# Three transformer layers with attention, delta-rule mixing and gated feed-forward

A Trainium2 kernel in raw Bass, and a series of changes to it. Each change is traced through the code, then its result is given.

The kernel runs six stages in turn: two calls of `mixer`, one of `third`, and an `ffn` after each, with the residual stream `x` in SBUF. Weights arrive slot by slot in the order of `plan()`: sync loads a slot into `raw`, and scalar and vector split it into a high part in `wh` and a low part in `wl`. Tensor accumulates three products per block into PSUM banks. Python generators in `hiq` and `loq`, advanced by `pump()`, interleave normalisation, attention and the delta-rule solve with these matmuls. Each operation goes to an engine queue with explicit semaphore tokens, the `done_` counters and the DMA semaphores, and tables such as `pt_free`, `g_free` and `use_tok` say when a bank or buffer may be reused.

## The inputs

The reference program's inputs, by name, type and shape:

~~~text
x: float32 [1, 256, 1024]
attn_norm: float32 [2, 1024]
a_w_qkv: float32 [1, 1024, 9216]
a_q_norm: float32 [1, 3, 64]
a_k_norm: float32 [1, 3, 64]
a_w_o: float32 [1, 1024, 1024]
b_w_qkv: float32 [1, 1024, 3072]
b_q_norm: float32 [1, 64]
b_k_norm: float32 [1, 64]
b_w_o: float32 [1, 1024, 1024]
ffn_norm: float32 [2, 1024]
ffn_w_up: float32 [2, 1024, 5632]
ffn_conv_w: float32 [2, 3, 5632]
ffn_conv_b: float32 [2, 5632]
ffn_w_down: float32 [2, 2816, 1024]
attn_norm_2: float32 [1, 1024]
w_in_2: float32 [1, 1024, 4872]
dn_conv_2: float32 [1, 4, 1536]
dn_a_log_2: float32 [1, 4]
dn_dt_bias_2: float32 [1, 4]
dn_out_norm_2: float32 [1, 128]
swa_q_norm_2: float32 [1, 64]
swa_k_norm_2: float32 [1, 64]
swa_sinks_2: float32 [1, 8]
rel_bias_2: float32 [32, 8]
w_branch_dn_2: float32 [1, 512, 1024]
w_branch_swa_2: float32 [1, 512, 1024]
w_out_2: float32 [1, 1024, 1024]
ffn_norm_2: float32 [1, 1024]
w_gate_2: float32 [1, 1024, 2816]
w_up_2: float32 [1, 1024, 2816]
w_down_2: float32 [1, 2816, 1024]
~~~

## The kernel

This version passes the check below. Parts that the changes do not touch are left out, as marked.

~~~python
from collections import deque
from contextlib import ExitStack
import numpy as np
import concourse.bass as bass
from concourse import mybir
F32 = mybir.dt.float32
F32R = mybir.dt.float32r
ALU = mybir.AluOpType
ACT = mybir.ActivationFunctionType
AX = mybir.AxisListType
P = 128
S = 256
D = 1024
FF = 2816
EPS = 1e-6
NEG = -1.0e30
BIG = 3.0e38
SCALE = 0.125
RAW, RING = 3, 3
DILATED = ((128, 1), (512, 4), (2048, 16))
DN0, Z0, BA0, SQ0, SK0, SV0, GT0 = 0, 1536, 2048, 2056, 2568, 2696, 2824
def r(a, b):
    return np.arange(a, b)
def cat(*a):
    return np.concatenate(a)
def qk_units(ng):
    return (((0, 0), (1, 0)), ((2, 0), (2, 1)), ((0, 1), (1, 1))) if ng == 3 else (((0, 0), (0, 1)),)
def plan():
    out = []
    def unit(name, layer, cols):
        for k in (0, 4):
            out.append((name, layer, list(range(k, k + 4)), cols))
    def wide(name, layer, n):
        for k in range(0, n, 2):
            out.append((name, layer, [k, k + 1], r(0, D)))
    def ffn(up, layer, off_gate, off_val, down):
        for i in range(13):
            if i < 11:
                g = r(256 * i, 256 * i + 256)
                if isinstance(up, tuple):
                    for k in (0, 4):
                        out.append((up, layer, list(range(k, k + 4)), g))
                else:
                    unit(up, layer, cat(g + off_gate, g + off_val))
            if i > 1:
                out.append((down, layer, [2 * i - 4, 2 * i - 3], r(0, D)))
    def qk(name, ng, hg):
        for blocks in qk_units(ng):
            unit(name, 0, cat(*[r(0, P) + 1024 * (ng * s + g) + 256 * hg + P * pr for g, pr in blocks for s in range(2)]))
    for half in range(2):
        for g in range(3):
            unit("a_w_qkv", 0, r(0, 512) + 6144 + 1024 * g + 512 * half)
        for hg in (2 * half, 2 * half + 1):
            qk("a_w_qkv", 3, hg)
    wide("a_w_o", 0, 8)
    ffn("ffn_w_up", 0, 0, FF, "ffn_w_down")
    for half in range(2):
        unit("b_w_qkv", 0, r(0, 512) + 2048 + 512 * half)
        for hg in (2 * half, 2 * half + 1):
            qk("b_w_qkv", 1, hg)
    wide("b_w_o", 0, 8)
    ffn("ffn_w_up", 1, 0, FF, "ffn_w_down")
    unit("w_in_2", 0, cat(r(BA0, BA0 + 8), r(SK0, SK0 + 256)))
    pairs = cat(*[cat(r(64 * h, 64 * h + 64), r(64 * h + 256, 64 * h + 320)) for h in range(4)])
    unit("w_in_2", 0, pairs + SQ0)
    for i in range(3):
        unit("w_in_2", 0, r(0, 512) + DN0 + 512 * i)
    unit("w_in_2", 0, r(Z0, Z0 + 512))
    for i in range(4):
        unit("w_in_2", 0, r(0, 512) + GT0 + 512 * i)
    wide("w_branch_swa_2", 0, 4)
    wide("w_branch_dn_2", 0, 4)
    wide("w_out_2", 0, 8)
    ffn(("w_gate_2", "w_up_2"), 0, 0, 0, "w_down_2")
    return out
class Table:
    def __init__(self):
        self.at, self.n = {}, 0
    def add(self, name, n):
        self.at[name] = (self.n, n)
        self.n += n
def tables():
    keep, a, b, c = Table(), Table(), Table(), Table()
    keep.add("ident", 128)
    for name in ("an0", "an1", "fn0", "fn1", "an2", "fn2"):
        keep.add(name, 8)
    keep.add("cw0", 176)
    keep.add("cw1", 176)
    keep.add("dnw", 48)
    keep.add("mhalf", 16)
    a.add("cos", 32)
    a.add("sin", 32)
    a.add("gain", 384)
    a.add("m0", 384)
    a.add("m1", 768)
    b.add("cos", 32)
    b.add("sin", 32)
    b.add("gain", 128)
    b.add("m0", 128)
    b.add("m1", 256)
    c.add("gq", 64)
    c.add("gk", 64)
    c.add("gout", 128)
    c.add("alog", 4)
    c.add("dtb", 4)
    c.add("sink", 8)
    c.add("relb", 8)
    c.add("cum", 128)
    c.add("blk", 128)
    c.add("sel", 256)
    c.add("strict", 128)
    c.add("lev", 768)
    c.add("lev0t", 128)
    return {"keep": keep, "a": a, "b": b, "c": c}
def constants():
# ... lines 116 to 123 left out
    def add(ok):
        return np.where(ok, 0.0, NEG).astype(f)
# ... lines 126 to 130 left out
    for n in range(6):
        b = 1 << n
        lev.append((i[None, :] // (2 * b) == i[:, None] // (2 * b)) & (i[None, :] % (2 * b) >= b) & (i[:, None] % (2 * b) < b))
    x = np.arange(384)
    sd = 255 - x
# ... lines 136 to 141 left out
    return {
        "ident": np.eye(P, dtype=f),
        "cos": rope_c.astype(f), "sin": rope_s.astype(f),
        "am0": np.concatenate([m[:P, :P] for m in dil], 1), "am1": np.concatenate([m[P:] for m in dil], 1),
        "bm0": causal[:P, :P], "bm1": causal[P:],
        "cum": (same & (i[:, None] <= i[None, :])).astype(f),
        "blk": same.astype(f),
        "sel": np.concatenate([np.repeat((i[:, None] // 64 == c), P, 1) for c in range(2)], 1).astype(f),
        "strict": (same & (i[:, None] > i[None, :])).astype(f),
        "lev": np.concatenate(lev, 1).astype(f), "lev0t": lev[0].T.astype(f),
        "onehot": np.ascontiguousarray(onehot),
    }
STOP = 6
def build(nc, dram, out):
    slots = plan()
    tabs = tables()
    with ExitStack() as ctx:
        def sb(name, shape, dt=F32):
            return ctx.enter_context(nc.sbuf_tensor(name, shape, dt))
        ENG = ("sync", "tensor", "vector", "scalar", "gpsimd")
        queue = {e: [] for e in ENG}
        count = {e: 0 for e in ENG}
        seen = {e: {} for e in ENG}
        done = {e: ctx.enter_context(nc.semaphore("done_" + e)) for e in ENG}
        handle = dict(tensor=nc.tensor, vector=nc.vector, scalar=nc.scalar, gpsimd=nc.gpsimd, sync=nc.sync)
        def op(e, fn, waits=(), inc=True):
            for s, v, name in waits:
                if seen[e].get(name, 0) < v:
                    seen[e][name] = v
                    queue[e].append(lambda h=handle[e], s=s, v=v: h.wait_ge(s, v))
# ... lines 172 to 178 left out
        def dma(e, dst, src, sem, waits=()):
            if sem not in dmas:
                dmas[sem] = [ctx.enter_context(nc.semaphore("dma_" + sem)), 0]
            dmas[sem][1] += 16
            s, v = dmas[sem]
            for w, wv, name in waits:
                if seen[e].get(name, 0) < wv:
                    seen[e][name] = wv
                    queue[e].append(lambda h=handle[e], w=w, wv=wv: h.wait_ge(w, wv))
            queue[e].append(lambda: handle[e].dma_start(dst, src).then_inc(s, 16))
            return (s, v, "dma_" + sem)
        def V(fn, *w):
            return op("vector", fn, w)
        def A(fn, *w):
            return op("scalar", fn, w)
        def G(fn, *w):
            return op("gpsimd", fn, w)
        def MM(o, l, rh, start, stop, *w, inc=False):
            return op("tensor", lambda e: e.matmul(o, l, rh, start=start, stop=stop, skip_group_check=True), w, inc)
        def TR(o, i, idn, *w, inc=False):
            return op("tensor", lambda e: e.transpose(o, i, idn), w, inc)
        x = sb("x", [P, 2, D])
        XH, XL = sb("XH", [P, 8, S], F32R), sb("XL", [P, 8, S], F32R)
        HH, HL = sb("HH", [P, 8, S], F32R), sb("HL", [P, 8, S], F32R)
# ... lines 203 to 207 left out
        NAR = 23300
        arena = sb("arena", [P, NAR])
        ps = ctx.enter_context(nc.psum_tensor("ps", [P, 4096], F32))
        bank = [ps[:, 512 * i:512 * i + 512] for i in range(8)]
        scr = nc.dram_tensor("scr", (P * 8 * 384,), F32).ap()
        def kt(name):
            o, n = tabs["keep"].at[name]
            return keep[:, o:o + n]
        ident = kt("ident")
        used = [0]
        def ar(n):
            o = used[0]
            used[0] += n
            assert used[0] <= NAR, used
            return arena[:, o:o + n]
        def bc(ap, shape):
            return ap.to_broadcast(shape)
        raw_tok, hi_tok, lo_tok, use_tok = {}, {}, {}, {}
        def width(n):
            _, _, ks, cols = slots[n]
            c = len(cols) * (2 if isinstance(slots[n][0], tuple) else 1)
            return len(ks), c
        def load(n):
            if n >= len(slots):
                return
            k, c = width(n)
            w = (hi_tok[n - RAW], lo_tok[n - RAW]) if n >= RAW else ()
            raw_tok[n] = dma("sync", raw[n % RAW][:, 0:k * c], dram["w"][n, :, 0:k * c], f"raw{n % RAW}", w)
        def split(n):
            if n >= len(slots):
                return
            k, c = width(n)
            a, h, l = raw[n % RAW][:, 0:k * c], wh[n % RING][:, 0:k * c], wl[n % RING][:, 0:k * c]
            free = (use_tok[n - RING],) if n >= RING else ()
            m = k * c // 2
            sides = (slice(0, m), slice(m, 2 * m))
            th = {}
            def high(i):
                o = sides[i]
                th[i] = A(lambda e: e.activation(h[:, o], a[:, o], ACT.Copy), raw_tok[n], *free)
            def low(i):
                o = sides[i]
                t = V(lambda e: e.tensor_tensor(l[:, o], a[:, o], h[:, o].bitcast(F32), ALU.subtract), raw_tok[n], th[i], *free)
                if i:
                    hi_tok[n], lo_tok[n] = th[1], t
                    load(n + RAW)
            late.extend([[(high, 0)], [(high, 1), (low, 0)], [(low, 1)]])
        def hurry():
            for f, i in late.popleft():
                f(i)
        cur = [0]
        hiq, loq, late = deque(), deque(), deque()
        def step(q):
            while q:
                try:
                    next(q[0])
                    return
                except StopIteration:
                    q.popleft()
        def pump():
            for g in list(hiq):
                try:
                    next(g)
                except StopIteration:
                    hiq.remove(g)
            step(loq)
            if late:
                hurry()
        def drain():
            while hiq or loq:
                pump()
        def rsqrt(v, n, eps, *w):
            t = V(lambda e: e.tensor_scalar(v, v, eps, None, ALU.add), *w)
            return G(lambda e: e.tensor_tensor(v, v, kt("mhalf")[:, 0:n], ALU.pow), t, keep_tok[0])
        keep_tok = [None]
        def slot_views(n):
            while n not in lo_tok:
                hurry()
            k, c = width(n)
            v = lambda t: t[:, 0:k * c].rearrange("p (k c) -> p k c", k=k)
            return v(wh[n % RING]), v(wl[n % RING]), (hi_tok[n], lo_tok[n])
        def next_slot():
            n = cur[0]
            cur[0] += 1
            return n
        def after(n, tok):
            use_tok[n] = tok
            split(n + RING)
        def unit_tok(outs, act, free, nslots=2):
            tok = None
            for si in range(nslots):
                n = next_slot()
                h, l, w = slot_views(n)
                ah, al, aw = act
                c = width(n)[1]
                for tt in range(2):
                    ww = list(w) + aw[tt][si] + (list(free) if si == 0 else [])
                    for j in range(4):
                        kk = 4 * si + j
                        t = slice(tt * P, tt * P + P)
                        first, last = kk == 0, kk == 4 * nslots - 1
                        o = outs[tt][:, 0:c]
                        MM(o, ah[:, kk, t], h[:, j, :], first, False, *ww)
                        MM(o, ah[:, kk, t], l[:, j, :], False, False)
                        tok = MM(o, al[:, kk, t], h[:, j, :], False, last, inc=(j == 3))
                        ww = []
                        if j == 3 and tt == 1:
                            after(n, tok)
                        if j % 2:
                            pump()
            return tok
        def unit_chan(outs, act, free, pumps=True):
            tok = None
            for si in range(2):
                n = next_slot()
                h, l, w = slot_views(n)
                ah, al, aw = act
                for nt in range(4):
                    ww = list(w) + aw[0][si] + aw[1][si] + (list(free) if si == 0 else [])
                    o = outs[nt // 2][:, (nt % 2) * S:(nt % 2) * S + S]
                    cols = slice(nt * P, nt * P + P)
                    for j in range(4):
                        kk = 4 * si + j
                        MM(o, h[:, j, cols], ah[:, kk, :], kk == 0 and nt % 2 == 0, False, *ww)
                        MM(o, h[:, j, cols], al[:, kk, :], False, False)
                        tok = MM(o, l[:, j, cols], ah[:, kk, :], False, kk == 7, inc=(j == 3))
                        ww = []
                    if nt == 3:
                        after(n, tok)
                    pump()
            return tok
        def slot_wide(act, kbase, first, last, free):
            n = next_slot()
            h, l, w = slot_views(n)
            ah, al, aw = act
# ... lines 343 to 364 left out
        pt_n = [0]
        def pt():
            i = pt_n[0] % 2
            pt_n[0] += 1
            return i, bank[6 + i]
        def so_far(*engines):
            return [(done[e], count[e], e) for e in engines]
        def fence(now):
            for e in ("tensor", "vector", "scalar", "gpsimd"):
                for s, v, name in now:
                    if name != e and v and seen[e].get(name, 0) < v:
                        seen[e][name] = v
                        queue[e].append(lambda h=handle[e], s=s, v=v: h.wait_ge(s, v))
        def transposed(src, kts, dh, dl, base, waits):
            toks = []
            for i0 in range(0, len(kts), 2):
                i, b = pt()
                grp = kts[i0:i0 + 2]
                n = len(grp)
                w = list(waits) + pt_free[i]
                for gi, k in enumerate(grp):
                    for tt in range(2):
# ... lines 387 to 397 left out
        def residual(tok, tt):
            out = []
            for hf in range(2):
                o, i = x[:, tt, 512 * hf:512 * hf + 512], bank[2 * tt + hf]
                out.append(V(lambda e, o=o, i=i: e.tensor_tensor(o, i, o, ALU.add), tok[2 * tt + hf]))
            g_free[tt] = out
            return out
# ... lines 405 to 443 left out
        def attention(items, area, Pb, PTb, st, finish, parts, halves):
            N = len(items)
            R = len(Pb)
# ... lines 447 to 474 left out
            def exps(i):
                s, p, c = state[i], Pb[i % R], 2 * (i % 4)
                for pi, (a, b) in enumerate(s["spans"]):
                    nm, den = st[:, c + pi:c + pi + 1], st[:, 8 + c + pi:9 + c + pi]
                    s["p"] = A(lambda e, a=a, b=b, nm=nm, den=den: e.activation(p[:, a:b], p[:, a:b], ACT.Exp, bias=nm, scale=-1.0, accum_out=den), s["m"])
            def turn(i):
# ... lines 481 to 503 left out
                if (i, "es") in state:
                    es = st[:, 24 + c:24 + c + parts]
                    t3 = V(lambda e: e.tensor_tensor(den, den, es, ALU.add), t3, state[i, "es"])
                s["rd"] = V(lambda e: e.reciprocal(rd, den), t3, *([state[i - 4]["on"]] if i >= 4 else []))
            def pv(i):
                s, it = state[i], items[i]
                j, bk = pt()
                w = s["ptc"] + pt_free[j] + list(it["deps"])
                for pi, (a, e) in enumerate(s["spans"]):
                    nb = (e - a) // P
                    for b in range(nb):
                        t = MM(bk[:, 64 * pi:64 * pi + 64], PTb[i % 2][:, a + b * P:a + b * P + P], it["v"][pi][b], b == 0, b == nb - 1, *w,
                               inc=(b == nb - 1 and pi == parts - 1))
                        w = []
                s["pv"] = t
                c = 2 * (i % 4)
                rd, dst = bc(st[:, 16 + c:16 + c + parts].unsqueeze(2), [P, parts, 64]), it["dst"]
                o = bk[:, 0:64 * parts].rearrange("p (a d) -> p a d", a=parts)
                s["on"] = V(lambda e: e.tensor_tensor(dst, o, rd, ALU.mult), t, s["rd"], *it.get("dfree", ()))
                pt_free[j] = [s["on"]]
            lag = 2 if halves else 3
            for i in range(N + lag + 1):
                while i < N and any(len(ut) < 2 for ut in items[i]["need"]):
                    yield
                if i > lag:
                    pv(i - lag - 1)
                if halves:
                    if i < N:
                        scores(i)
                    yield
                if lag <= i < N + lag:
                    turn(i - lag)
                if halves:
                    if i < N:
# ... lines 538 to 547 left out
        def load_table(name, waits):
            n = tabs[name].n
            t = ar(n)
            tok = dma("gpsimd", t, dram[name], "tab_" + name, waits)
            return (lambda k: t[:, tabs[name].at[k][0]:tabs[name].at[k][0] + tabs[name].at[k][1]]), tok
        def rope_tables(tab, ng, GC, GS, dep):
            cosv = tab("cos").rearrange("p (t d) -> p t d", t=2)
            sinv = tab("sin").rearrange("p (t d) -> p t d", t=2)
            gv = tab("gain").rearrange("p (g s d) -> p g s d", g=ng, s=2)
            last = None
            for g in range(ng):
                for tt in range(2):
                    cb = bc(cosv[:, tt, :].unsqueeze(1), [P, 2, 16])
# ... lines 561 to 565 left out
                    V(lambda e, gg=gg, ss=ss, s0=s0: e.scalar_tensor_tensor(ss[:, :, 0:8], gg[:, :, 8:16], 8.0, s0, ALU.mult, ALU.mult))
                    last = V(lambda e, gg=gg, ss=ss, s1=s1: e.scalar_tensor_tensor(ss[:, :, 8:16], gg[:, :, 0:8], 8.0, s1, ALU.mult, ALU.mult))
            return last
        def mixer(tabname, ng, norm_gain, last, between=lambda: None):
            used[0] = 0
            now = so_far("tensor", "vector", "scalar", "gpsimd")
            tab, tdep = load_table(tabname, now)
            GC = ar(ng * 256).rearrange("p (g t s d) -> p g t s d", g=ng, t=2, s=2)
            GS = ar(ng * 64).rearrange("p (g t s d) -> p g t s d", g=ng, t=2, s=2)
            Vt = ar(2 * ng * D).rearrange("p (t g n) -> p t g n", t=2, g=ng)
            qkT = [ar(ng * 1024).rearrange("p (g c t) -> p g c t", g=ng, c=4) for _ in range(2)]
            sqs, qn, tp, ssb = [[ar(512), ar(512)]], [ar(512), ar(512)], [ar(128), ar(128)], small[:, 16:32]
            sqs.append([arena[:, NAR - 1280 + 512 * i:NAR - 768 + 512 * i] for i in range(2)])
            np_ = 768 if ng == 3 else 384
            Pb, PTb = [ar(np_), ar(np_), arena[:, NAR - 2048:NAR - 2048 + np_]], [ar(np_), ar(np_)]
            att = [ar(512).rearrange("p (t d) -> p t d", t=2) for _ in range(2)]
            assert used[0] <= NAR - 2048, used
            act = (XH, XL, norm_x(norm_gain, last, between))
            fence(now)
            td = rope_tables(tab, ng, GC, GS, tdep)
            vt, att_free, qk_free, out_tok = [], [[], []], [[], []], {}
            rope_done, turned, nq = [[], []], [[[], []], [[], []]], [0]
            un = [0]
            def heads(pair, tok, blocks, T, wfree, ut, wait):
# ... lines 590 to 592 left out
                def go():
                    for tt in range(2):
                        t2 = V(lambda e, a=sq[tt], ss=ssb[:, 8 * tt:8 * tt + 8]: e.tensor_reduce(ss, v3(a), AX.X, ALU.add), sqt[tt])
                    t3 = rsqrt(ssb, 16, 64 * EPS, t2)
                    yield
                    yield
                    free, fin = list(sqt), []
                    for tt in range(2):
                        src, a, b = bank[2 * pair + tt], sq[tt], qn[tt]
# ... lines 602 to 639 left out
                hiq.append(go())
            def finish_for(hg):
                def finish(toks):
                    qk_free[hg % 2] = toks
# ... lines 644 to 648 left out
            def group(hg, units):
                items = []
                T = qkT[hg % 2]
# ... lines 652 to 663 left out
            def free_of(pair):
                while g_free[pair] is None:
                    pump()
                return g_free[pair]
# ... lines 668 to 694 left out
        def ffn(cw, norm_gain, last):
            used[0] = 0
            Y = [ar(1024).rearrange("p (n t) -> p n t", n=4) for _ in range(2)]
            base = so_far("vector", "scalar", "gpsimd")
            act = (XH, XL, norm_x(norm_gain, last))
            free, hfree, htok, yfree = [b45_free[0] + base, pt_free[0] + pt_free[1] + base], {}, {}, [base, base]
            for i in range(13):
                if i < 11:
                    p = i % 2
                    y = Y[p]
                    bb = [bank[4 + 2 * p], bank[5 + 2 * p]]
                    tok = unit_chan(bb, act, free[p])
                    u = [bb[n // 2][:, (n % 2) * S:(n % 2) * S + S] for n in range(4)]
                    if cw is None:
                        t = A(lambda e, y=y, b=bb[0]: e.activation(y[:, 0:2, :].rearrange("p n t -> p (n t)"), b, ACT.Silu), tok, *yfree[p])
                        t2 = V(lambda e, y=y, b=bb[1]: e.tensor_tensor(y[:, 2:4, :].rearrange("p n t -> p (n t)"),
                                                                       y[:, 0:2, :].rearrange("p n t -> p (n t)"), b, ALU.mult), t, tok, *yfree[p])
                        free[p] = [t, t2]
                    else:
                        ts, t1 = [], []
                        each = []
                        for n in range(4):
                            ch = 2 * i + n if n < 2 else 22 + 2 * i + n - 2
                            w = cw[:, 4 * ch:4 * ch + 4]
                            yn, un = y[:, n, :], u[n]
                            each.append((n, w, yn, un))
                            t1.append(A(lambda e, yn=yn, un=un, w=w: e.activation(yn, un, ACT.Identity, bias=w[:, 3:4], scale=w[:, 2:3]), tok, *yfree[p]))
                        for n, w, yn, un in each:
                            t2 = V(lambda e, yn=yn, un=un, w=w: e.scalar_tensor_tensor(yn[:, 1:S], un[:, 0:S - 1], w[:, 1:2], yn[:, 1:S], ALU.mult, ALU.add), t1[n | 1], tok)
                            t3 = V(lambda e, yn=yn, un=un, w=w: e.scalar_tensor_tensor(yn[:, 2:S], un[:, 0:S - 2], w[:, 0:1], yn[:, 2:S], ALU.mult, ALU.add), t2)
                            ts.append(t3)
                        free[p] = [t1[3], t3]
                        t = A(lambda e, y=y: e.activation(y[:, 0:2, :], y[:, 0:2, :], ACT.Silu), ts[1])
                        t2 = V(lambda e, y=y: e.tensor_tensor(y[:, 2:4, :], y[:, 0:2, :], y[:, 2:4, :], ALU.mult), t, ts[3])
                    k = (2 * i) % 8
                    back = [hfree[i - 4]] if i >= 4 else []
                    th = A(lambda e, y=y, k=k: e.activation(HH[:, k:k + 2, :], y[:, 2:4, :], ACT.Copy), t2, *back)
                    tl = V(lambda e, y=y, k=k: e.tensor_tensor(HL[:, k:k + 2, :], y[:, 2:4, :], HH[:, k:k + 2, :].bitcast(F32), ALU.subtract), th, *back)
                    htok[i] = [th, tl]
                    yfree[p] = [th, tl]
                if i > 1:
                    d = i - 2
                    tok = slot_wide((HH, HL, htok[d]), (2 * d) % 8, d == 0, d == 10, lambda tt: g_free[tt])
                    hfree[d] = tok[3]
            return tok
        rot = [0]
        def rot4():
            i = rot[0] % 4
            rot[0] += 1
            return (b45_free, i) if i < 2 else (pt_free, i - 2), bank[4 + i]
        def third(norm_gain, last):
# ... lines 746 to 749 left out
            KQ = ar(2048)
            QE = ar(1024).rearrange("p (h t) -> p h t", h=4)
            KBE = ar(1024).rearrange("p (t n) -> p t n", t=2)
            Ar, AT = [ar(1024).rearrange("p (t n) -> p t n", t=2) for _ in range(2)]
            Er = ar(1024).rearrange("p (t n) -> p t n", t=2)
            QKT = ar(1024)
            ST = ar(512)
            kT = ar(256)
            SKVf = ar(512)
            SKV = SKVf.rearrange("p (t n) -> p t n", t=2)
            Z = ar(1024).rearrange("p (t n) -> p t n", t=2)
            GA = ar(4096)
            GAv = GA.rearrange("p (w t n) -> p w t n", w=2, t=2)
            XT = R1.rearrange("p (c t) -> p c t", c=12)
            KQv = KQ.rearrange("p (t h n) -> p t h n", t=2, h=4)
            T = KQ[:, 0:1024].rearrange("p (t n) -> p t n", t=2)
            TT = KQ[:, 1024:2048].rearrange("p (t n) -> p t n", t=2)
            ARG, DM, DT = [R1[:, 1024 * i:1024 * i + 1024].rearrange("p (t n) -> p t n", t=2) for i in range(3)]
            QKTv = QKT.rearrange("p (t n) -> p t n", t=2)
            B = GA[:, 0:2048].rearrange("p (h n) -> p h n", h=8)
            PP = [GA[:, 2048 + 384 * i:2432 + 384 * i] for i in range(5)]
            Aout, qT = Z, AT.rearrange("p t n -> p (t n)").rearrange("p (c t) -> p c t", c=4)
            h4 = lambda ap: ap.rearrange("p (h d) -> p h d", h=4)
            sv = lambda a, n: small[:, a:a + n]
            beta, gg, gc, eg, dk, bg = [sv(64 + 8 * i, 8) for i in range(6)]
            gl, egl, t8a, t8b, t8c, rsn = sv(112, 8), sv(120, 16), sv(136, 8), sv(144, 8), sv(152, 8), sv(160, 16)
            nsink, gq8, gk8, sqs = sv(176, 8), tab("gq"), tab("gk"), sv(224, 16)
            act = (XH, XL, norm_x(norm_gain, last))
            fence(now)
            act_tok = sum(act[2][0] + act[2][1], [])
            st, silu_tok, un = {}, {}, [0]
            onehot = QKT[0:32, 0:128]
            td1 = dma("gpsimd", onehot, dram["onehot"], "tab_onehot", now)
            for q in (gq8, gk8):
                tg8 = V(lambda e, q=q: e.tensor_scalar(q, q, 8.0, None, ALU.mult), tdep)
            tg8 = V(lambda e: e.tensor_scalar(nsink, tab("sink"), -1.0, None, ALU.mult), tdep)
            qt, kvt, bt = [], [], []
            def bias():
                lines = GA[:, 0:3072].rearrange("p (h n) -> p h n", h=8)
                relb = GA[0:32, 3072:4096].rearrange("p (h n) -> p h n", h=8)
                t = G(lambda e: e.tensor_copy(relb, bc(tab("relb")[0:32, :].unsqueeze(2), [32, 8, P])), tdep, *act_tok)
                for o in (0, 2 * P):
                    tm = G(lambda e, o=o: e.memset(lines[:, :, o:o + P], NEG), *act_tok)
                for _ in range(6):
                    yield
                rows = [tm]
                for hh in range(2):
                    i, b = pt()
                    w = [t, td1] + pt_free[i]
                    for h in range(4):
                        tt_ = MM(b[:, h * P:h * P + P], relb[:, 4 * hh + h, :], onehot, True, True, *w, inc=(h == 3))
                        w = []
                    rows.append(A(lambda e, hh=hh, b=b: e.activation(lines[:, 4 * hh:4 * hh + 4, P:2 * P], h4(b), ACT.Copy), tt_))
                    pt_free[i] = [rows[-1]]
                ts = dma("gpsimd", scr.rearrange("(p n) -> p n", p=P), GA[:, 0:3072], "scr_out", rows)
# ... lines 805 to 807 left out
                bt.extend([tB, tB])
            def unit(chan=False):
                pair = un[0] % 2
                un[0] += 1
                while g_free[pair] is None:
                    pump()
                outs = [bank[2 * pair], bank[2 * pair + 1]]
                return pair, outs, (unit_chan if chan else unit_tok)(outs, act, g_free[pair])
            raw_rows = Er[:, :, 0:264]
            t8 = lambda ap: ap.rearrange("p (t h) -> p t h", t=2)
            def scalars(raws):
# ... lines 819 to 831 left out
                st["beta"] = tbeta = V(lambda e: e.reciprocal(beta, t8a), tb)
                tk = V(lambda e: e.tensor_reduce(sk.rearrange("p (t h) -> p t h", t=2), k4(kk), AX.X, ALU.add), tk)
                tk = rsqrt(sk, 4, 64 * EPS, tk)
                yield
                t1 = V(lambda e: e.tensor_scalar(u1, q, 1.0, None, ALU.add), tq)
                tl = A(lambda e: e.activation(l, u1, ACT.Ln), t1)
                t2 = V(lambda e: e.reciprocal(t8a, u1), t1, tbeta)
                yield
                t3 = V(lambda e: e.tensor_scalar(u1, u1, -1.0, None, ALU.add), t2, tl)
                t3 = V(lambda e: e.tensor_tensor(q, q, u1, ALU.subtract), t3)
                t3 = V(lambda e: e.tensor_tensor(q, q, t8a, ALU.mult), t3, t2)
                t3 = V(lambda e: e.tensor_tensor(l, l, q, ALU.add), t3, tl)
                t3 = V(lambda e: e.scalar_tensor_tensor(l, z, 0.0, l, ALU.max, ALU.add), t3)
                ta = A(lambda e: e.activation(t8c[:, 0:4], tab("alog"), ACT.Exp), t3, tdep)
                rs = bc(sk.rearrange("p (t h) -> p t h", t=2).unsqueeze(3), [P, 2, 2, 64])
                tk = V(lambda e: e.tensor_tensor(k4(kk), k4(k), rs, ALU.mult), tk)
                gkb = bc(gk8.unsqueeze(1).unsqueeze(1), [P, 2, 2, 64])
                tk = V(lambda e: e.tensor_tensor(k4(kk), k4(kk), gkb, ALU.mult), tk, tg8)
                tv = A(lambda e: e.activation(SKV[:, :, P:2 * P], raw_rows[:, :, 136:264], ACT.Copy), *raws)
                st["raw_end"] = [tk, tv]
                yield
                yield
                al = bc(t8c[:, 0:4].unsqueeze(1), [P, 2, 4])
                st["g"] = tg = V(lambda e: e.scalar_tensor_tensor(t8(l), t8(l), -1.0, al, ALU.mult, ALU.mult), ta, t3)
                i, bk = pt()
                for tt in range(2):
                    t = TR(bk[:, tt * P:tt * P + P], SKV[:, tt, 0:P], ident, tk, *pt_free[i], inc=(tt == 1))
                t = A(lambda e: e.activation(kT, bk[:, 0:S], ACT.Copy), t)
                pt_free[i] = [t]
                kvt.extend([t, tv])
                yield
                i, bsum = pt()
                w = [tg, tdep] + pt_free[i]
                for tt in range(2):
                    gs = gg[:, 4 * tt:4 * tt + 4]
                    MM(bsum[:, 4 * tt:4 * tt + 4], tab("cum"), gs, True, True, *w)
                    MM(bsum[:, 8 + 4 * tt:12 + 4 * tt], tab("blk"), gs, True, True)
                    for c in range(2):
                        o = 16 + 8 * tt + 4 * c
                        t = MM(bsum[:, o:o + 4], tab("sel")[:, P * c:P * c + P], gs, True, True, inc=True)
                    w = []
                t1 = V(lambda e: e.tensor_copy(gc, bsum[:, 0:8]), t)
                t2 = V(lambda e: e.tensor_tensor(gl, bsum[:, 8:16], gc, ALU.subtract), t, t1)
                t3 = A(lambda e: e.activation(egl, bsum[:, 16:32], ACT.Exp), t2)
                t4 = A(lambda e: e.activation(eg, gc, ACT.Exp), t1)
                t5 = A(lambda e: e.activation(dk, gl, ACT.Exp), t2)
                t6 = V(lambda e: e.tensor_tensor(bg, beta, eg, ALU.mult), t4, tbeta)
                pt_free[i] = [t2, t3]
                st["gc"], st["egl"], st["eg"], st["dk"], st["bg"] = t1, t3, t4, t5, t6
            def band_q(pair, outs, tok):
                ta = [A(lambda e, tt=tt: e.activation(R2[:, tt, 512:1024], outs[tt], ACT.Square), tok) for tt in range(2)]
                def go():
                    for tt in range(2):
# ... lines 885 to 889 left out
                    for tt in range(2):
                        a, rs = R2[:, tt, 0:512], bc(sqs[:, 8 * tt:8 * tt + 8].unsqueeze(2), [P, 8, 64])
                        t1 = V(lambda e, a=a, rs=rs, tt=tt: e.tensor_tensor(v3(a), v3(outs[tt]), rs, ALU.mult), t, ta[tt])
                        fin.append(V(lambda e, a=a: e.tensor_tensor(v3(a), v3(a), bc(gq8.unsqueeze(1), [P, 8, 64]), ALU.mult), t1, tg8))
                    g_free[pair] = list(fin)
                    for _ in range(3):
                        yield
# ... lines 897 to 907 left out
                hiq.append(go())
            def conv(i, pair, outs, tok):
                dnw = kt("dnw")
                each = [(4 * i + n, dnw[:, 16 * i + 4 * n:16 * i + 4 * n + 4], XT[:, 4 * i + n, :], outs[n // 2][:, (n % 2) * S:(n % 2) * S + S])
# ... lines 912 to 927 left out
            def solve():
# ... lines 929 to 992 left out
                for tt in range(2):
                    d, dt = DM[:, tt, :], DT[:, tt, :]
                    m1, m2 = bc(tab("strict").unsqueeze(1), [P, 4, P]), bc(tab("cum").unsqueeze(1), [P, 4, P])
                    tb = G(lambda e, dt=dt, m2=m2: e.tensor_tensor(h4(dt), h4(dt), m2, ALU.mult), tdt[tt])
                    ta = V(lambda e, d=d, m1=m1: e.tensor_tensor(h4(d), h4(d), m1, ALU.mult), tdm[tt])
                    ta = V(lambda e, d=d, s=f(beta, tt): e.tensor_tensor(h4(d), h4(d), s, ALU.mult), ta)
                    for hp in range(2):
                        (fl, fi), b = rot4()
                        w = [tkq[(tt, 0)], tkq[(tt, 1)]] + fl[fi]
                        for h in range(2):
                            kq = KQv[:, tt, 2 * hp + h, :]
                            t = MM(b[:, h * S:h * S + S], kq[:, 0:P], kq, True, True, *w, inc=(h == 1))
                            w = []
                        bv = b.rearrange("p (h n) -> p h n", h=2)
                        hs = slice(256 * hp, 256 * hp + 256)
                        v2 = lambda ap: ap.rearrange("p (h n) -> p h n", h=2)
                        tA = V(lambda e, tt=tt, hs=hs, bv=bv, d=d: e.tensor_tensor(v2(Ar[:, tt, hs]), bv[:, :, 0:P], v2(d[:, hs]), ALU.mult), t, ta)
                        tQ = V(lambda e, tt=tt, hs=hs, bv=bv, dt=dt: e.tensor_tensor(v2(QKTv[:, tt, hs]), bv[:, :, P:S], v2(dt[:, hs]), ALU.mult), t, tb)
                        fl[fi] = [tA, tQ]
                    st[("A", tt)] = tA
                    st["qk"] = tQ
                    yield
                lev = lambda n: bc(tab("lev")[:, P * n:P * n + P].unsqueeze(1), [P, 4, P])
                l0t, idb = bc(tab("lev0t").unsqueeze(1), [P, 4, P]), bc(ident.unsqueeze(1), [P, 4, P])
                ring = [[Er[:, 0, :], Er[:, 1, :]], [ST, SKVf]]
                tat, tT, tTT, te, efree, tx, xfree = {}, {}, {}, {}, {}, {}, {}
                def mask(n, tt, E=G):
                    o = ring[n % 2][tt]
                    te[(n, tt)] = E(lambda e: e.tensor_tensor(h4(o), h4(AT[:, tt, :]), lev(n), ALU.mult), tat[tt], *efree.get((n - 2, tt), []))
                for tt in range(2):
                    (fl, fi), b = rot4()
                    w = [st[("A", tt)]] + fl[fi]
                    for h in range(4):
                        t = TR(b[:, h * P:h * P + P], Ar[:, tt, h * P:h * P + P], ident, *w, inc=(h == 3))
                        w = []
                    tat[tt] = A(lambda e, tt=tt, b=b: e.activation(AT[:, tt, :], b, ACT.Copy), t)
                    fl[fi] = [tat[tt]]
                    a, q = Ar[:, tt, :], T[:, tt, :]
                    t1 = V(lambda e, a=a, q=q: e.tensor_tensor(h4(q), h4(a), l0t, ALU.mult), st[("A", 1)], st["qk"], tat[tt])
                    tT[tt] = V(lambda e, q=q: e.tensor_tensor(h4(q), idb, h4(q), ALU.subtract), t1)
                    mask(1, tt, (G, V)[tt])
                    yield
                for tt, E in ((0, G), (1, V)):
                    qq = TT[:, tt, :]
                    t1 = E(lambda e, tt=tt, qq=qq: e.tensor_tensor(h4(qq), h4(AT[:, tt, :]), lev(0), ALU.mult), tat[tt], st["qk"], st[("A", 1)])
                    tTT[tt] = E(lambda e, qq=qq: e.tensor_tensor(h4(qq), idb, h4(qq), ALU.subtract), t1)
                def first(n, tt):
                    (fl, fi), b = rot4()
                    w = [te[(n, tt)], tT[tt]] + fl[fi]
                    E = ring[n % 2][tt]
                    for h in range(4):
                        c = slice(h * P, h * P + P)
                        t = MM(b[:, c], E[:, c], T[:, tt, c], True, True, *w, inc=(h == 3))
                        w = []
                    efree[(n, tt)] = [t]
                    tx[tt] = A(lambda e: e.activation(Ar[:, tt, :], b, ACT.Copy), t, tT[tt], *xfree.get(tt, []))
                    fl[fi] = [tx[tt]]
                    if n < 5:
                        mask(n + 1, tt)
                def second(n, tt):
                    (f1, i1), b1 = rot4()
# ... lines 1054 to 1121 left out
            O = T
# ... lines 1123 to 1198 left out
            def finish(toks):
                yield
                st["yswa"] = transposed(Aout, [0, 1, 2, 3], HH, HL, 4, toks)
                st["swa_end"] = so_far("tensor", "vector", "scalar")
                yield
# ... lines 1204 to 1241 left out
            for hf in range(2):
                for tt in range(2):
                    c = slice(512 * hf, 512 * hf + 512)
                    m, o, b = GAv[:, 0, tt, c], GAv[:, 1, tt, c], bank[2 * tt + hf]
                    t = V(lambda e, m=m, b=b: e.tensor_tensor(m, m, b, ALU.mult), tok[2 * tt + hf], *gate_tok)
                    tn[(tt, hf)] = V(lambda e, o=o, m=m: e.tensor_tensor(m, m, o, ALU.add), t, *tm)
            th = []
            for hf in range(2):
                th += transposed(GAv[:, 0], list(range(4 * hf, 4 * hf + 4)), HH, HL, 4 * hf, [tn[(0, hf)], tn[(1, hf)]])
            for i in range(4):
                tok = slot_wide((HH, HL, th[2 * i:2 * i + 2]), 2 * i, i == 0, i == 3, lambda tt: [tn[(tt, 0)], tn[(tt, 1)]])
# ... lines 1253 to 1255 left out
            xt.append([dma("sync", x[:, tt, :], dram["x"][0, tt * P:tt * P + P, :], f"x{tt}")] * 2)
        for n in range(RAW):
            load(n)
        for n in range(RING):
            split(n)
        stages = [lambda t: mixer("a", 3, kt("an0"), t, lambda: [hurry() for _ in range(3)]), lambda t: ffn(kt("cw0"), kt("fn0"), t),
                  lambda t: mixer("b", 1, kt("an1"), t), lambda t: ffn(kt("cw1"), kt("fn1"), t),
                  lambda t: third(kt("an2"), t), lambda t: ffn(None, kt("fn2"), t)]
        tok = None
        for s in stages[:STOP]:
            tok = s(tok)
        ends = residual(tok, 0) + residual(tok, 1)
        assert STOP < 6 or cur[0] == len(slots), (cur, len(slots))
        for tt in range(2):
            dma("sync", out[0, tt * P:tt * P + P, :], x[:, tt, :], f"out{tt}", ends[2 * tt:2 * tt + 2])
        for name, (s, v) in dmas.items():
            queue["sync"].append(lambda s=s, v=v: nc.sync.wait_ge(s, v))
        block = ctx.enter_context(nc.Block())
        @block.sync
        def _(e):
            for f in queue["sync"]:
                f()
        @block.gpsimd
        def _(e):
            for f in queue["gpsimd"]:
                f()
        @block.scalar
        def _(e):
            for f in queue["scalar"]:
                f()
        @block.vector
        def _(e):
            for f in queue["vector"]:
                f()
        @block.tensor
        def _(e):
            for f in queue["tensor"]:
                f()
# ... lines 1294 to 1304 left out
    def rows(v):
        return np.broadcast_to(np.ascontiguousarray(v).reshape(1, -1), (P, v.size))
    def col(v):
        return v.reshape(-1, P).T
    def taps(*v):
        return np.stack([col(q) for q in v], 2).reshape(P, -1)
# ... lines 1311 to 1333 left out
def kernel(**inputs):
# ... lines 1335 to 1338 left out
    dram = {k: nc.dram_tensor(f"in_{k}", v.shape, F32, kind="ExternalInput").ap() for k, v in arrays.items()}
    out = nc.dram_tensor("out", (1, S, D), F32, kind="ExternalOutput").ap()
# ... lines 1341 to 1344 left out
~~~

## The check

Each version is built for the chip and then run in the instruction-level simulator with its race detector on. The run must end, and the outputs must be finite and agree with the reference within bounds. A version can fail by a data race (a PSUM bank conflict among them), a semaphore race, a deadlock, NaN or inf, wrong values, a read of memory that it has not written, or a refusal by the build. The simulator fills memory that was never written with NaN and refuses most reads of bytes that still belong to an earlier tile.

## Change 1, to the kernel above

~~~diff
--- before.py
+++ after.py
@@ -25,6 +25,10 @@
     return np.concatenate(a)
 def qk_units(ng):
     return (((0, 0), (1, 0)), ((2, 0), (2, 1)), ((0, 1), (1, 1))) if ng == 3 else (((0, 0), (0, 1)),)
+def order(ng):
+    if ng == 3:
+        return (("v", 0), ("qk", 0), ("qk", 1), ("v", 1), ("qk", 2), ("qk", 3))
+    return (("v", 0), ("qk", 0), ("qk", 1), ("qk", 2), ("v", 1), ("qk", 3))
 def plan():
     out = []
     def unit(name, layer, cols):
@@ -47,17 +51,17 @@
     def qk(name, ng, hg):
         for blocks in qk_units(ng):
             unit(name, 0, cat(*[r(0, P) + 1024 * (ng * s + g) + 256 * hg + P * pr for g, pr in blocks for s in range(2)]))
-    for half in range(2):
-        for g in range(3):
-            unit("a_w_qkv", 0, r(0, 512) + 6144 + 1024 * g + 512 * half)
-        for hg in (2 * half, 2 * half + 1):
-            qk("a_w_qkv", 3, hg)
+    def qkv(name, ng):
+        for what, i in order(ng):
+            if what == "v":
+                for g in range(ng):
+                    unit(name, 0, r(0, 512) + 2048 * ng + 1024 * g + 512 * i)
+            else:
+                qk(name, ng, i)
+    qkv("a_w_qkv", 3)
     wide("a_w_o", 0, 8)
     ffn("ffn_w_up", 0, 0, FF, "ffn_w_down")
-    for half in range(2):
-        unit("b_w_qkv", 0, r(0, 512) + 2048 + 512 * half)
-        for hg in (2 * half, 2 * half + 1):
-            qk("b_w_qkv", 1, hg)
+    qkv("b_w_qkv", 1)
     wide("b_w_o", 0, 8)
     ffn("ffn_w_up", 1, 0, FF, "ffn_w_down")
     unit("w_in_2", 0, cat(r(BA0, BA0 + 8), r(SK0, SK0 + 256)))
~~~

This change introduces `order(ng)` and builds both mixers' weight slots through `qkv`, placing the second value slot of the one-group mixer after the third query-key unit instead of before it. Two things are to be checked: whether `mixer` with `ng` equal to 1 takes its slots from `next_slot` in the sequence `order(1)` lays down, and whether `2048 * ng` selects the value columns for both mixers.

`order(1)` yields `("v", 0)`, `("qk", 0)`, `("qk", 1)`, `("qk", 2)`, `("v", 1)`, `("qk", 3)`. The first mixer with its output weights fills 40 slots and its `ffn` 33, so `b_w_qkv` starts at slot 73, two slots a unit. Slots 79 and 80 held value half 1 and now hold query-key unit 2; slots 81 and 82 hold the reverse.

`next_slot` returns `cur[0]` and adds one, without looking at what the slot contains, and the diff touches no line of `mixer`. The kernel passes with v, qk, qk, v, qk, qk, so `mixer` still uses the fourth unit as values and the fifth as queries and keys. Both kinds are four blocks of 512 columns, so `width` and the slot count stay equal and nothing stops the build.

`2048 * ng` is 6144 for three groups and 2048 for one, the former constants, and `order(3)` keeps the former sequence. The column choice holds. In the second mixer, value half 1 is computed from query and key weights, and head group 2 from value weights: finite, wrong outputs.

Verdict: it gives wrong values.

Result: the version gave wrong values.

~~~text
output 0 (1, 256, 1024): relative error 1.144e+00 (under 2e-2 is asked for); farthest at (0, 116, 699): -547.8222045898438 for 682.1026611328125
~~~

## Change 2, to the kernel above

~~~diff
--- before.py
+++ after.py
@@ -790,7 +790,7 @@
                 t = G(lambda e: e.tensor_copy(relb, bc(tab("relb")[0:32, :].unsqueeze(2), [32, 8, P])), tdep, *act_tok)
                 for o in (0, 2 * P):
                     tm = G(lambda e, o=o: e.memset(lines[:, :, o:o + P], NEG), *act_tok)
-                for _ in range(6):
+                for _ in range(3):
                     yield
                 rows = [tm]
                 for hh in range(2):
@@ -850,7 +850,6 @@
                 tv = A(lambda e: e.activation(SKV[:, :, P:2 * P], raw_rows[:, :, 136:264], ACT.Copy), *raws)
                 st["raw_end"] = [tk, tv]
                 yield
-                yield
                 al = bc(t8c[:, 0:4].unsqueeze(1), [P, 2, 4])
                 st["g"] = tg = V(lambda e: e.scalar_tensor_tensor(t8(l), t8(l), -1.0, al, ALU.mult, ALU.mult), ta, t3)
                 i, bk = pt()
@@ -1016,9 +1015,9 @@
                 l0t, idb = bc(tab("lev0t").unsqueeze(1), [P, 4, P]), bc(ident.unsqueeze(1), [P, 4, P])
                 ring = [[Er[:, 0, :], Er[:, 1, :]], [ST, SKVf]]
                 tat, tT, tTT, te, efree, tx, xfree = {}, {}, {}, {}, {}, {}, {}
-                def mask(n, tt, E=G):
+                def mask(n, tt):
                     o = ring[n % 2][tt]
-                    te[(n, tt)] = E(lambda e: e.tensor_tensor(h4(o), h4(AT[:, tt, :]), lev(n), ALU.mult), tat[tt], *efree.get((n - 2, tt), []))
+                    te[(n, tt)] = G(lambda e: e.tensor_tensor(h4(o), h4(AT[:, tt, :]), lev(n), ALU.mult), tat[tt], *efree.get((n - 2, tt), []))
                 for tt in range(2):
                     (fl, fi), b = rot4()
                     w = [st[("A", tt)]] + fl[fi]
@@ -1030,7 +1029,7 @@
                     a, q = Ar[:, tt, :], T[:, tt, :]
                     t1 = V(lambda e, a=a, q=q: e.tensor_tensor(h4(q), h4(a), l0t, ALU.mult), st[("A", 1)], st["qk"], tat[tt])
                     tT[tt] = V(lambda e, q=q: e.tensor_tensor(h4(q), idb, h4(q), ALU.subtract), t1)
-                    mask(1, tt, (G, V)[tt])
+                    mask(1, tt)
                     yield
                 for tt, E in ((0, G), (1, V)):
                     qq = TT[:, tt, :]
~~~

This change removes three yields from `bias` and one from `scalars`, and issues every `mask` on gpsimd, including the `mask(1, 1)` that vector ran. Two things are to be checked: whether the gpsimd write of `SKVf` in `mask(1, 1)` is ordered after every earlier access to it, and whether `bias` and `scalars`, resumed earlier, still find valid `pt_free` tokens and ready operands.

`mask(1, 1)` writes `ring[1][1]`, which is `SKVf`, and waits on `tat[1]`; `efree` has no entry for level -1. `tat[1]` is a scalar copy behind four transposes, and these wait on `st[("A", 1)]`, a vector token. The Trainium skill's PSUM page states that matmuls complete in program order and that the scalar and vector queues are strict FIFO. `tat[1]` therefore covers all earlier tensor and scalar accesses, and vector's up to `st[("A", 1)]`. The vector operations printed between that token and the mask, `tQ`, `t1` and `tT`, write `QKT` and `T`. Afterwards `first(1, 1)` waits on `te[(1, 1)]`, and `mask(3, 1)` on `efree[(1, 1)]`. The write is ordered on both sides.

In `bias`, `pt()`, the four matmuls carrying `pt_free[i]`, the scalar copy and the new `pt_free[i]` stand without a `yield` between them; in `scalars` the key transposes do too. Fewer yields move whole steps only. The operands keep their tokens: `t` and `td1` for the matmuls, `ta` and `t3` for `st["g"]`, `tk` for the transposes. Each token names an operation already queued, so no wait closes a circle.

Verdict: it passes the check.

Result: the version passed the check.

## Change 3, on top of change 2

~~~diff
--- before.py
+++ after.py
@@ -151,7 +151,7 @@
         "lev": np.concatenate(lev, 1).astype(f), "lev0t": lev[0].T.astype(f),
         "onehot": np.ascontiguousarray(onehot),
     }
-STOP = 6
+STOP = 5
 def build(nc, dram, out):
     slots = plan()
     tabs = tables()
@@ -859,19 +859,19 @@
                 pt_free[i] = [t]
                 kvt.extend([t, tv])
                 yield
-                i, bsum = pt()
+                i, bk = pt()
                 w = [tg, tdep] + pt_free[i]
                 for tt in range(2):
                     gs = gg[:, 4 * tt:4 * tt + 4]
-                    MM(bsum[:, 4 * tt:4 * tt + 4], tab("cum"), gs, True, True, *w)
-                    MM(bsum[:, 8 + 4 * tt:12 + 4 * tt], tab("blk"), gs, True, True)
+                    MM(bk[:, 4 * tt:4 * tt + 4], tab("cum"), gs, True, True, *w)
+                    MM(bk[:, 8 + 4 * tt:12 + 4 * tt], tab("blk"), gs, True, True)
                     for c in range(2):
                         o = 16 + 8 * tt + 4 * c
-                        t = MM(bsum[:, o:o + 4], tab("sel")[:, P * c:P * c + P], gs, True, True, inc=True)
+                        t = MM(bk[:, o:o + 4], tab("sel")[:, P * c:P * c + P], gs, True, True, inc=True)
                     w = []
-                t1 = V(lambda e: e.tensor_copy(gc, bsum[:, 0:8]), t)
-                t2 = V(lambda e: e.tensor_tensor(gl, bsum[:, 8:16], gc, ALU.subtract), t, t1)
-                t3 = A(lambda e: e.activation(egl, bsum[:, 16:32], ACT.Exp), t2)
+                t1 = V(lambda e: e.tensor_copy(gc, bk[:, 0:8]), t)
+                t2 = V(lambda e: e.tensor_tensor(gl, bk[:, 8:16], gc, ALU.subtract), t, t1)
+                t3 = A(lambda e: e.activation(egl, bk[:, 16:32], ACT.Exp), t2)
                 t4 = A(lambda e: e.activation(eg, gc, ACT.Exp), t1)
                 t5 = A(lambda e: e.activation(dk, gl, ACT.Exp), t2)
                 t6 = V(lambda e: e.tensor_tensor(bg, beta, eg, ALU.mult), t4, tbeta)
~~~

This change lowers `STOP` to 5 and renames `bsum` to `bk` in `scalars`, the name the preceding key transpose already uses for its bank. Two things are to be checked: whether the queued `kT` activation, when its lambda runs, reads the bank its transposes wrote, and whether `stages[:STOP]` still covers all that the reference output contains.

The `kT` copy is queued as `lambda e: e.activation(kT, bk[:, 0:S], ACT.Copy)`, with `bk` captured by name. The engine blocks run their queues only after every stage has been traced. By then the second `i, bk = pt()` has rebound the name to the bank of the sums. `pt` hands out `bank[6]` and `bank[7]` in turn, and no other generator calls it at the intervening `yield`, so the turn is kept. The transposes got their bank from arguments evaluated at the call, so they wrote the other one.

The copy waits only on the transposes' token `t`. The `cum`, `blk` and `sel` matmuls into the sums bank wait on `tg`, `tdep` and that bank's own `pt_free[i]`; this copy's token goes to the other bank's entry. Scalar reads the bank while tensor writes it, unordered. The Trainium skill's PSUM page calls two engines on one bank and quadrant a collision, whichever bytes they touch.

`stages[:STOP]` also loses `ffn(None, kt("fn2"), t)`, so the output lacks the last feed-forward term. Values are compared only after the run; the race in `third` comes first.

Verdict: it fails with a data race.

Result: the version failed with a data race.

~~~text
PsumBankConflict: PSUM bank conflict (core 0): Activation READ(ps) and the earlier PE WRITE(ps) both use PSUM bank 7, partitions 0-31, and nothing orders them: the earlier instruction is PE instruction #4837 and engine Activation is only synchronized with PE instructions through #4824. Two engines may not access one 2048-byte PSUM bank within the same 32-partition quadrant at the same time, reads included and whether or not their bytes overlap (here partitions 0-127 on PE and 0-127 on Activation): the bank is one single-ported RAM per partition and the hardware does not arbitrate. On trn2 the NEFF runs to completion and NRT reports TRAINIUM_NC_ERROR_TYPE_PSUM_COLLISION (NRT_EXEC_COMPLETED_WITH_ERR, code 1004), a colliding read can return corrupted data and a colliding Activation or DVE write is mostly dropped; measured for every pairing of a PE write, an Activation read or write and a DVE read or write in one block, clean across quadrants and across banks. Order the two with a semaphore wait, or put them on different banks. (neuron-cc's scheduler fences such pairs, in a pass concourse does not run; Tile serializes the accesses to each PSUM bank.)
[cut]
~~~
